# A change to a kernel

A Trainium2 kernel in raw Bass. Each change is traced through the code before it is run; then its result is given, and at the end why.

## The inputs

From the reference program:

~~~python
D_MODEL = 1024
BATCH = 1
SEQ = 512
DEPTH = 2
DEC_BATCH = 8
DEC_SEQ = 4
PAST_LEN = 256
PAGE_SIZE = 128
N_A = DEPTH // 2
N_B = DEPTH - N_A
RWKV_HEAD = 64
RWKV_H = D_MODEL // RWKV_HEAD
LORA_DECAY = 64
LORA_A = 64
LORA_V = 32
LORA_G = 160
GN_EPS = 64e-5
N_HEADS = 16
HEAD_DIM = 64
N_KV = 4
GROUP = N_HEADS // N_KV
CMP_STRIDE = 16
CMP_LEN = 2 * CMP_STRIDE
CMP_HID = 2 * HEAD_DIM
SEL_BLOCK = 64
N_SEL = 16
WINDOW = 512
Q_BLOCK = 64
QROW_BUDGET = 256
D_FF = 2816
RMS_EPS = 1e-6
NEG_INF = -1e30
FORCED_SCORE = 1e4
kernel_name = 'yoco_rwkv7_nsa_macaron_step'
RWKV_PARAMS = ('rw_mu', 'rw_w_rkv', 'rw_w0', 'rw_w1', 'rw_w2', 'rw_a0', 'rw_a1', 'rw_a2',
               'rw_g1', 'rw_g2', 'rw_k_k', 'rw_k_a', 'rw_r_k', 'rw_lnx_w', 'rw_lnx_b', 'rw_w_o')
~~~

The reference program's inputs, by name, type and shape:

~~~text
x_prompt: float32 [1, 512, 1024]
x_sample: float32 [8, 4, 1024]
cache_cs: float32 [20, 128, 4, 4, 64]
cache_win: float32 [8, 256, 2, 4, 64]
state_shift: float32 [1, 8, 1024]
state_wkv: float32 [1, 8, 16, 64, 64]
page_table: int32 [8, 2]
norm_g: float32 [2, 3, 1024]
ffn_w_in: float32 [2, 2, 1024, 5632]
ffn_w_out: float32 [2, 2, 2816, 1024]
rw_mu: float32 [1, 6, 1024]
rw_w_rkv: float32 [1, 3, 1024, 1024]
rw_w0: float32 [1, 1024]
rw_w1: float32 [1, 1024, 64]
rw_w2: float32 [1, 64, 1024]
rw_a0: float32 [1, 1024]
rw_a1: float32 [1, 1024, 64]
rw_a2: float32 [1, 64, 1024]
rw_g1: float32 [1, 1024, 160]
rw_g2: float32 [1, 160, 1024]
rw_k_k: float32 [1, 1024]
rw_k_a: float32 [1, 1024]
rw_r_k: float32 [1, 16, 64]
rw_lnx_w: float32 [1, 1024]
rw_lnx_b: float32 [1, 1024]
rw_w_o: float32 [1, 1024, 1024]
rw_v0: float32 [0, 1024]
rw_v1: float32 [0, 1024, 32]
rw_v2: float32 [0, 32, 1024]
kv_norm_g: float32 [1024]
kv_w: float32 [1024, 1536]
cmp_pos: float32 [2, 32, 64]
cmp_w1: float32 [2, 2048, 128]
cmp_w2: float32 [2, 128, 64]
b_w_in: float32 [1, 1024, 1072]
b_w_o: float32 [1, 1024, 1024]
final_g: float32 [1024]
~~~

## The kernel

This version passes the check below. Parts that the changes do not touch are left out, as marked.

~~~python
import math
from contextlib import ExitStack
import numpy as np
import concourse.bass as bass
from concourse import mybir
F32 = mybir.dt.float32
F32R = mybir.dt.float32r
I32 = mybir.dt.int32
ALU = mybir.AluOpType
ACT = mybir.ActivationFunctionType
AX = mybir.AxisListType.X
P = 128
D = 1024
DT = D // P
SEQ, DEC_B, DEC_T = 512, 8, 4
TOK = SEQ + DEC_B * DEC_T
HALF = TOK // 2
# ... lines 18 to 21 left out
NH, HD, NKV = 16, 64, 4
PAST, PAGE = 256, 128
# ... lines 24 to 28 left out
RMS_EPS, GN_EPS = 1e-6, 64e-5
# ... lines 30 to 43 left out
S_A, S_R, S_B, S_K, S_V, S_XR, S_XK = (i * SLOT for i in (1, 2, 3, 4, 5, 6, 7))
# ... lines 45 to 49 left out
CHB = S_XR
# ... lines 51 to 58 left out
ATAB = VTOK + 2560
# ... lines 60 to 82 left out
C_ID, C_ONE, C_BLK, C_HSEL, C_RESET = 0, 128, 256, 384, 512
C_MP = C_RESET + TOK
C_MD = C_MP + 9 * 64
C_I = C_MD + 5 * 32
C_SEQ = C_I + 64
C_PAR = C_SEQ + 8
(Q_G00, Q_G01, Q_G02, Q_G10, Q_G11, Q_G12, Q_KVN, Q_FIN, Q_MU, Q_W0, Q_A0, Q_KK, Q_KA, Q_RK, Q_LNW,
 Q_LNB) = (0, 1, 2, 3, 4, 5, 6, 7, 8, 14, 15, 16, 17, 18, 19, 20)
NPAR = 22
C_ALL = C_PAR + NPAR * 8
M_STRICT, M_INCL, M_LOW, M_UP = 0, 1, 2, 3
# ... lines 94 to 99 stand in the diff
def constants():
    c = np.zeros((P, C_ALL), np.float32)
    c[:, C_ID:C_ID + P] = np.eye(P)
    c[:, C_ONE:C_ONE + P] = 1.0
    same = (np.arange(P)[:, None] // HD) == (np.arange(P)[None, :] // HD)
    c[:, C_BLK:C_BLK + P] = same
    hs = np.zeros((P, DT, NH), np.float32)
    for ft in range(DT):
        hs[np.arange(P), ft, 2 * ft + np.arange(P) // HD] = 1.0
# ... lines 109 to 121 left out
    own = t // DEC_T == s // DEC_T
# ... lines 123 to 154 left out
class Steps:
    def __init__(self, engine, sem):
        self.engine, self.sem, self.n = engine, sem, 0
    def do(self, instruction):
        instruction.then_inc(self.sem, 1)
        self.n += 1
        return self.n
    def wait(self, n=None):
        self.engine.wait_ge(self.sem, self.n if n is None else n)
def program(nc, I, O):
    with ExitStack() as ctx:
        def sb(name, shape, dt=F32):
            return ctx.enter_context(nc.sbuf_tensor(name, shape, dt))
        def sem(name):
            return ctx.enter_context(nc.semaphore(name))
        base = -(-nc.sbuf_base // 32) * 32
# ... lines 171 to 177 stand in the diff
        hh, hl = split_at("hh", HH, FTA, TOK), split_at("hl", HL, FTA, TOK)
        wh, wl = split_at("wh", WH, 2, RAW), split_at("wl", WL, 2, RAW)
        const = sb("const", [P, C_ALL])
        sg = sb("sg", [P, 2, TOK])
        wc = sb("wc", [P, DT, 16])
        st = sb("st", [P, DT, HD])
        sm = sb("sm", [P, 2, 16])
        cbias = sb("cbias", [P, 4])
        ptab = sb("ptab", [1, DEC_B * NPG], I32)
        pst = ctx.enter_context(nc.psum_tensor("banks", [P, 8, 512], F32))
        def ar(off, *shape, p0=0, p1=P):
            n = 1
            for x in shape:
                n *= x
            v = arena[p0:p1, off:off + n]
            if len(shape) == 2:
                v = v.rearrange("p (a b) -> p a b", a=shape[0])
            elif len(shape) == 3:
                v = v.rearrange("p (a b c) -> p a b c", a=shape[0], b=shape[1])
            elif len(shape) == 4:
                v = v.rearrange("p (a b c d) -> p a b c d", a=shape[0], b=shape[1], c=shape[2])
            return v
# ... lines 200 to 203 left out
        blk = const[:, C_BLK:C_BLK + P]
        hsel = const[:, C_HSEL:C_HSEL + DT * NH].rearrange("p (f h) -> p f h", f=DT)
        reset = const[:, C_RESET:C_RESET + TOK]
        def par(q, ft):
            return const[:, C_PAR + q * 8 + ft:C_PAR + q * 8 + ft + 1]
        def halves(ap):
            return ap.rearrange("p (h c) -> p h c", h=2)
        def bank2(b):
            return pst[:, b:b + 2, 0:HALF]
# ... lines 213 to 215 left out
        t_a, t_r, t_b, t_k, t_v = (ar(x, DT, TOK) for x in (S_A, S_R, S_B, S_K, S_V))
        t_ar = ar(S_A, 2, DT, TOK)
        w_w1, w_a1, w_g1 = ar(LORA, DT, 64), ar(LORA + 512, DT, 64), ar(LORA + 1024, DT, 160)
        w_w2, w_a2 = ar(LORA + 2304, D, p1=64), ar(LORA + 3328, D, p1=64)
        gs = ar(GS, 2, TOK)
        shift0 = ar(SHIFT0, DT, DEC_B)
        w_g2a, w_g2b = ar(G2, D), ar(G2 + 1024, D, p1=32)
        expand = ar(G2 + 1024, D, p0=32, p1=48)
        bc = ar(BC, TOK, p0=32, p1=48)
        shifts = ar(BC + TOK, DT, 9)
        tmp = [ar(LORA + n * TOK, TOK) for n in range(8)]
# ... lines 227 to 233 stand in the diff
        kvT = ar(KV, 12, TOK)
        cmpT = ar(CMPT, 2, 2, CMPTOK)
        cw1 = ar(CW1, 2, 32, P)
        chid = ar(CSM, 4, 2, 160)
        cpos = ar(CSM + 1280, 2, 32, p1=64)
        cw2 = ar(CSM + 1344, 2, HD)
        cred = ar(CSM + 1472, 2, P, p1=64)
        ctmp = ar(CSM + 1728, 32, P, p1=64)
        kcmp = ar(TAIL, 2, 160)
        vcmp_p, vcmp_d = ar(TAIL + 320, 256, p1=32), ar(TAIL + 576, 256)
        v_slc, v_win, v_new = ar(VTOK, 4, 256), ar(VTOK + 1024, 4, 256), ar(VTOK + 2048, 2, 256, p1=32)
        kwin_c, kslc_c = ar(KWIN_C, DEC_B, 2, PAST), ar(KSLC_C, DEC_B * NPG, 2, PAGE)
        vslc_c, vwin_c = ar(VSLC_C, DEC_B * NPG, 256), ar(VWIN_C, DEC_B * NPG, 256)
# ... lines 247 to 264 left out
        oh_done, o_split, keys_kept, eps_set = sem("oh_done"), sem("o_split"), sem("keys_kept"), sem("eps_set")
# ... lines 266 to 275 left out
        temps_free, bonus_done, shifts_done, shift_out = (
            sem("temps_free"), sem("bonus_done"), sem("shifts_done"), sem("shift_out"))
        filled = [sem(f"buf{b}_filled") for b in range(4)]
        emptied = [sem(f"buf{b}_emptied") for b in range(4)]
        pe_order = sem("pe_order")
        al_ready, xt_ready, st_ready = sem("al_ready"), sem("xt_ready"), sem("st_ready")
        s0_in, um_ready, um_used, wkv_ready, wkv_out = (
            sem("s0_in"), sem("um_ready"), sem("um_used"), sem("wkv_ready"), sem("wkv_out"))
        dve_step, act_step, pool_step = sem("dve_step"), sem("act_step"), sem("pool_step")
        gn_sq, gn_root = sem("gn_sq"), sem("gn_root")
        expand_in, chid_zero = sem("expand_in"), sem("chid_zero")
        kv_done, kv_out, cache_cmp_in, cw_in, cprod, cred_done = (
            sem("kv_done"), sem("kv_out"), sem("cache_cmp_in"), sem("cw_in"), sem("cprod"), sem("cred_done"))
        cmp_mm, cmp_ev, win_out = sem("cmp_mm"), sem("cmp_ev"), sem("win_out")
        table_in, caches_in, vwin_in, att_in = sem("table_in"), sem("caches_in"), sem("vwin_in"), sem("att_in")
        vt_mm, vt_ev = sem("vt_mm"), sem("vt_ev")
# ... lines 292 to 300 left out
        g_p = sb("g_p", [P, 4, 48])
# ... lines 302 to 304 left out
        def _(sp):
# ... lines 306 to 329 left out
            for half in range(2):
                sp.dma_start(hT[:, 4 * half:4 * half + 4], I["x"][:, 4 * half:4 * half + 4])\
                    .then_inc(x_in[half], 16)
# ... lines 333 to 351 left out
            sp.wait_ge(win_out, 16 * (4 + DEC_B))
        @block.tensor
        def _(pe):
# ... lines 355 to 367 left out
            def times(bank, s, tile, ah, al, start, stop):
                w = slice(tile * P, (tile + 1) * P)
                for wt, a, first, last in ((wh, ah, start, False), (wh, al, False, False), (wl, ah, False, stop)):
                    for half in range(2):
                        ins = mm(pst[:, bank + half, 0:HALF], wt[:, s, w], a[:, half * HALF:(half + 1) * HALF],
# ... lines 373 to 407 left out
            def ffn(f, n):
                split_stage(f"inA{f}", xn_ready(n))
# ... lines 410 to 422 stand in the diff
                                              src[:, ft, half * HALF:(half + 1) * HALF],
                                              start=(ft == 0), stop=(ft == DT - 1))
                        last.then_inc(multiplied[s], 1)
            fills = [0, 0, 0, 0]
            def fill(b):
                if fills[b]:
                    pe.wait_ge(emptied[b], fills[b])
                fills[b] += 1
                return pst[:, 2 * b:2 * b + 2, :]
            def got(b):
                pe.wait_ge(emptied[b], fills[b])
# ... lines 434 to 530 left out
            for u in range(5):
# ... lines 532 to 557 left out
                if u < 4:
                    for q in range(2):
# ... lines 560 to 589 left out
                        last.then_inc(filled[0], 1)
# ... lines 591 to 600 left out
                        last.then_inc(filled[1], 1)
# ... lines 602 to 609 left out
                        last.then_inc(filled[2], 1)
                else:
                    pe.wait_ge(s0_in, 16)
# ... lines 613 to 617 left out
                    last.then_inc(filled[3], 1)
# ... lines 619 to 625 left out
                    last.then_inc(filled[1], 1)
# ... lines 627 to 630 left out
                    last.then_inc(filled[0], 1)
                    got(0)
                    buf = wide(fill(2))
# ... lines 634 to 637 left out
                    last.then_inc(filled[2], 1)
                    got(2)
                    buf = wide(fill(1))
                    for h in range(NH):
                        r, co = cols(h, 0, 32)
                        o = (h % 2) * 512 + (h // 2) * 64
                        f = slice(64 * (h % 2), 64 * (h % 2) + 64)
# ... lines 645 to 676 stand in the diff
                                      start=True, stop=True)
                        else:
                            mm(buf[:, half, 0:HALF], w_g2a[:, ft * P:(ft + 1) * P], gs[:, 0, t],
                               start=True, stop=False)
# ... lines 681 to 689 stand in the diff
            pe.wait_ge(xn_done, 2)
            project("kv", xn)
            for b in (0, 1):
                pe.wait_ge(taken[b], STAGES["kv"][0] + 3)
            pe.wait_ge(kv_done, 1)
            pe.wait_ge(cache_cmp_in, 16 * DEC_B * NPG)
# ... lines 696 to 818 left out
            def sample_values(u):
# ... lines 820 to 824 left out
                for x in range(2):
# ... lines 826 to 837 left out
                    mm(both(out), v_new[:, 0, c], both(pt[0:32, 5, :]), start=False, stop=False,
                       skip_group_check=True)
                    last = mm(both(out), v_new[:, 1, c], both(pt[0:32, 6, :]), start=False, stop=True,
                              skip_group_check=True)
# ... lines 842 to 863 left out
        def _(act):
# ... lines 865 to 882 left out
            def squares(name, n, tiles):
                k0 = STAGES[name][0]
                def finish(i, s):
                    act.wait_ge(taken[s], i + k0 + 1)
                    for m in range(tiles):
# ... lines 888 to 890 left out
                        act.activation(sg[:, x, :], hT[:, bass.ds(t, 1), :].rearrange("p o c -> p (o c)"),
                                       ACT.Square).then_inc(sq_done, 1)
# ... lines 893 to 899 stand in the diff
                        act.wait_ge(xr_done, splits * DT + ft + 1)
                        act.activation(xh[:, ft, :], xr[:, ft, :], ACT.Copy).then_inc(xh_done, 1)
            def ffn(f, n, following=None):
                def hidden(name, before):
                    k0 = STAGES[name][0]
                    def finish(i, s):
                        act.wait_ge(multiplied[s], i + k0 + 1)
                        act.wait_ge(hid_done[s], i + before)
                        act.activation(halves(sg[:, s, :]), bank2(4 * s), ACT.Silu).then_inc(gate_done[s], 1)
                        act.wait_ge(taken[s], i + k0 + 1)
                        act.activation(hh[:, bass.ds(2 * i + s, 1), :].rearrange("p o c -> p (o c)"),
                                       sg[:, s, :], ACT.Copy).then_inc(hid_hi[s], 1)
# ... lines 912 to 921 left out
            seen = [0, 0, 0, 0]
            def empty(b):
                seen[b] += 1
                act.wait_ge(filled[b], seen[b])
                return pst[:, 2 * b:2 * b + 2, :]
            def skip(*bs):
# ... lines 928 to 934 stand in the diff
                act.wait_ge(acc_step, ft)
                act.activation(sg[:, ft % 2, :], hT[:, ft, :], ACT.Square).then_inc(sq_done, 1)
# ... lines 937 to 940 left out
            for n, (fn, out) in enumerate(((ACT.Tanh, sg[0:64, 0, :]), (ACT.Copy, sg[0:64, 1, :]),
# ... lines 942 to 946 left out
                act.activation(halves(out), pst[0:m, 2 * n:2 * n + 2, 0:HALF], fn).then_inc(lora_act, 1)
# ... lines 948 to 956 left out
            for n in range(2 * pairs):
                s = n % 2
                act.wait_ge(multiplied[s], k0 + n // 2 + 1)
                for m in range(2):
                    ins = act.activation(halves(t_v[:, 2 * n + m, :]), bank2(4 * s + 2 * m), ACT.Copy)
                ins.then_inc(taken[s], 1)
            k0 = STAGES["rk"][0]
            for m in range(DT):
# ... lines 965 to 971 left out
                act.activation(EX, KP, ACT.Exp, scale=-DECAY).then_inc(exps_done, 1)
                act.wait_ge(multiplied[s], k0 + m // 2 + 1)
                act.activation(halves(KR), bank2(2), ACT.Copy)
                act.activation(halves(RR), bank2(0), ACT.Copy).then_inc(taken[s], 1)
                act.wait_ge(kkmax_done, m + 1)
                act.activation(SQ, SQ, ACT.Sqrt).then_inc(kkroot_done, 1)
            act.wait_ge(bonus_mm, DT)
            act.activation(halves(bc), pst[32:48, 6:8, 0:HALF], ACT.Copy).then_inc(bonus_done, 1)
# ... lines 980 to 982 left out
            for u in range(5):
                n = P if u < 4 else 32
                levels = LEVELS_P if u < 4 else LEVELS_D
                for b, dst in ((0, V_), (1, B_), (2, K_)):
                    act.activation(dst[0:n], flat(empty(b)[0:n]), ACT.Copy).then_inc(emptied[b], 1)
                skip(3, 0, 1, 2, 3)
                for x in range(len(levels)):
                    if u < 4:
                        act.activation(PP, flat(empty(0)), ACT.Copy).then_inc(emptied[0], 1)
                    else:
                        src = flat(empty(0)[0:32]).rearrange("p (a c) -> p a c", a=NH)[:, :, 0:32]
# ... lines 994 to 996 left out
                if u < 4:
                    for q in range(2):
                        r = slice(64 * q, 64 * q + 64)
                        act.activation(PP[r], flat(empty(3)[r]), ACT.Copy).then_inc(emptied[3], 1)
                        act.activation(UU[r], flat(empty(0)[r]), ACT.Copy).then_inc(emptied[0], 1)
                        t0 = u * P + 64 * q
                        buf = empty(1)
                        for p in range(2):
                            f = slice(64 * p, 64 * p + 64)
                            ins = act.activation(t_r[f, :, t0:t0 + 64],
                                                 buf[f, p, :].rearrange("p (f t) -> p f t", f=DT), ACT.Copy)
                        ins.then_inc(emptied[1], 1)
                        skip(2)
                else:
                    act.activation(PP[0:32], flat(empty(3)[0:32]), ACT.Copy).then_inc(emptied[3], 1)
                    buf = empty(1)
                    for p in range(2):
                        f = slice(64 * p, 64 * p + 64)
                        ins = act.activation(y0[f].rearrange("p f x t -> p (f x t)"), buf[f, p, :], ACT.Copy)
                    ins.then_inc(emptied[1], 1)
                    skip(0)
                    act.activation(UU[0:32], flat(empty(2)[0:32]), ACT.Copy).then_inc(emptied[2], 1)
                    skip(1)
# ... lines 1020 to 1032 stand in the diff
            ffn(1, 3)
            norm(3, None)
            k0, pairs, _ = STAGES["kv"]
            for n in range(2 * pairs):
                s = n % 2
                act.wait_ge(multiplied[s], k0 + n // 2 + 1)
                for m in range(2):
                    ins = act.activation(halves(kvT[:, 2 * n + m, :]), bank2(4 * s + 2 * m), ACT.Copy)
                ins.then_inc(taken[s], 1)
# ... lines 1042 to 1049 left out
            for kv in range(2):
                act.wait_ge(cmp_mm, 2 + kv)
                for p in range(2):
                    act.activation(chid[:, 2 * kv + p, :, 0:NBLK],
                                   pst[:, 2 * kv + p, 0:2 * NBLK].rearrange("p (x n) -> p x n", x=2),
                                   ACT.Gelu_apprx_tanh, bias=cbias[:, kv:kv + 1]).then_inc(cmp_ev, 1)
# ... lines 1056 to 1060 left out
            for n in range(10):
                act.wait_ge(vt_mm, n + 1)
                b = n % 4
                if n < 8:
                    dst, m = (v_slc, v_win)[n // 4][:, n % 4, :], P
                else:
                    dst, m = v_new[:, n - 8, :], 32
                act.activation(dst, pst[0:m, b, 0:256], ACT.Copy).then_inc(vt_ev, 1)
            act.wait_ge(kv_out, 16)
            split("inA2", 0, 0)
            for ft in range(DT):
                act.wait_ge(acc_step, EV * 4 + ft)
                act.activation(sg[:, ft % 2, :], hT[:, ft, :], ACT.Square).then_inc(sq_done, 1)
# ... lines 1074 to 1077 left out
            for n in range(2 * pairs):
# ... lines 1079 to 1082 left out
                for m in range(2):
                    ins = act.activation(halves(qT[:, 2 * n + m, :]), bank2(4 * s + 2 * m), ACT.Copy,
                                         scale=HD ** -0.5)
                ins.then_inc(taken[s], 1)
            act.wait_ge(gate_mm, 1)
            act.activation(halves(gT), pst[0:48, 0:2, 0:HALF], ACT.Sigmoid).then_inc(gate_sig, 1)
# ... lines 1089 to 1095 left out
            def exps(e):
# ... lines 1097 to 1099 left out
                for n, c in enumerate((slice(1024, 1024 + NCMP), slice(0, nk), slice(512, 512 + nk))):
                    ins = act.activation(s[:, c], s[:, c], ACT.Exp, bias=sm[:, x, 4 + n:5 + n],
# ... lines 1102 to 1115 left out
            for u in range(4):
# ... lines 1117 to 1119 left out
                for n, c in enumerate((slice(0, 128), slice(128, 416), slice(416, 704))):
                    ins = act.activation(s[:, c], s[:, c], ACT.Exp, bias=sm[:, x, 4 + n:5 + n],
# ... lines 1122 to 1141 left out
        def _(dve):
            own = Steps(dve, dve_step)
            do = own.do
# ... lines 1145 to 1170 left out
            def norm(n, q, splits=None, last=False):
                dve.wait_ge(root_done, n + 1)
                do(dve.reciprocal(sg[:, 1, :], sg[:, 0, :]))
                own.wait()
# ... lines 1175 to 1178 left out
                dst = xn if splits is None else xr
                for ft in range(DT):
                    ins = dve.scalar_tensor_tensor(out=dst[:, ft, :], in0=hT[:, ft, :], scalar=par(q, ft),
                                                   in1=sg[:, 1, :], op0=ALU.mult, op1=ALU.mult)
                    if last:
                        ins.then_inc(y_done, 1)
                    elif splits is not None:
                        ins.then_inc(xr_done, 1)
# ... lines 1187 to 1190 left out
                elif not last:
                    ins.then_inc(xn_done, 1)
# ... lines 1193 to 1209 left out
            def add(name, tiles, factor, n=None):
                k0 = STAGES[name][0]
                def finish(i, s):
                    dve.wait_ge(multiplied[s], i + (k0 + 1))
                    for m in range(tiles):
                        dst = hT[:, bass.ds((2 * i + s) * tiles + m, 1), :]\
                            .rearrange("p o (h c) -> p (o h) c", h=2)
                        ins = dve.scalar_tensor_tensor(out=dst, in0=bank2(4 * s + 2 * m), scalar=factor,
                                                       in1=dst, op0=ALU.mult, op1=ALU.add)
                    ins.then_inc(taken[s], 1)
# ... lines 1220 to 1223 left out
            seen = [0, 0, 0, 0]
            def empty(b):
                seen[b] += 1
                dve.wait_ge(filled[b], seen[b])
                return pst[:, 2 * b:2 * b + 2, :]
            def skip(*bs):
# ... lines 1230 to 1236 stand in the diff
            for ft in range(DT):
                sum_square(0, ft, ft % 2)
            split("inA0", 0, 0)
# ... lines 1240 to 1246 left out
            do(dve.tensor_tensor(xx[:, :, 1:SEQ], xn[:, :, 0:SEQ - 1], xn[:, :, 1:SEQ], ALU.subtract))
            do(dve.tensor_scalar(xx[:, :, 0:1], xn[:, :, 0:1], -1.0, None, ALU.mult))
            do(dve.tensor_tensor(dx[:, :, :, 1:DEC_T], dv[:, :, :, 0:DEC_T - 1], dv[:, :, :, 1:DEC_T], ALU.subtract))
# ... lines 1250 to 1252 left out
            own.wait()
            for c, dst in ((3, xs_w), (4, xs_a), (5, xs_g), (0, xs_r), (1, xs_k), (2, xs_v)):
                for ft in range(DT):
                    ins = dve.scalar_tensor_tensor(out=dst[:, ft, :], in0=xx[:, ft, :], scalar=par(Q_MU + c, ft),
                                                   in1=xn[:, ft, :], op0=ALU.mult, op1=ALU.add)
                ins.then_inc(xs_done, 1)
# ... lines 1259 to 1265 left out
            for m in range(DT):
# ... lines 1267 to 1277 left out
                own.wait()
                dve.tensor_tensor(SQ, KK_, KK_, ALU.mult).then_inc(kksq_done, 1)
                dve.wait_ge(kksum_done, m + 1)
                dve.tensor_scalar(halves(SQ), bank2(4), 1e-24, None, ALU.max).then_inc(kkmax_done, 1)
# ... lines 1282 to 1284 left out
                own.wait()
# ... lines 1286 to 1290 left out
                own.wait()
                do(dve.tensor_tensor(KK_, KK_, SQ, ALU.mult))
                own.wait()
# ... lines 1294 to 1300 left out
                dve.tensor_tensor(t_k[:, m, :], KP, EN, ALU.mult).then_inc(temps_free, 1)
# ... lines 1302 to 1309 left out
            for u in range(5):
# ... lines 1311 to 1320 left out
                dve.wait_ge(emptied[3], seen[3])
                do(dve.tensor_tensor(by_head(XT[0:n], c), by_head(ABT[0:n], c), mask(M_UP), ALU.mult))
                own.wait()
                dve.tensor_tensor(by_head(X_[0:n], c), by_head(X_[0:n], c), eye, ALU.add).then_inc(emptied[0], 1)
                dve.tensor_tensor(by_head(XT[0:n], c), by_head(XT[0:n], c), eye, ALU.add).then_inc(xt_ready, 1)
# ... lines 1326 to 1328 left out
                dve.wait_ge(emptied[0], seen[0])
                dve.wait_ge(xt_ready, u + 1)
                for x in range(len(levels)):
# ... lines 1332 to 1339 left out
                    if x < len(levels) - 1:
                        dve.wait_ge(emptied[1], seen[1])
                        dve.wait_ge(emptied[2], seen[2])
                if u < 4:
                    for q in range(2):
# ... lines 1345 to 1347 left out
                        dve.tensor_tensor(st[:], st[:], buf, ALU.add).then_inc(emptied[2], 1)
                        dve.wait_ge(emptied[2], seen[2])
                        w = wc[:, :, 2 * u + q:2 * u + q + 1].to_broadcast([P, DT, HD])
                        dve.tensor_tensor(st[:], st[:], w, ALU.mult).then_inc(st_ready, 1)
                        st_ready_n[0] += 1
                else:
                    skip(3)
                    dve.wait_ge(emptied[3], seen[3])
                    skip(1)
                    buf = flat(empty(0)[0:32]).rearrange("p (f k i) -> p k f i", f=DT, k=2)
                    pp = PP[0:32].rearrange("p (k f i) -> p k f i", k=2, f=DT)
                    for k in range(2):
# ... lines 1360 to 1365 stand in the diff
                        f = slice(64 * p, 64 * p + 64)
                        src = buf[f, p, :].rearrange("p (f t) -> p f t", f=DT)[:, :, 0:32]
# ... lines 1368 to 1373 stand in the diff
                        dve.wait_ge(emptied[b], seen[b])
                        w = wc[:, ft, 8:16].unsqueeze(2).to_broadcast([P, DEC_B, HD])
# ... lines 1376 to 1407 stand in the diff
            finish = add("wo", 2, 1.0, 2)
            with dve.Fori(0, STAGES["wo"][1]) as i:
# ... lines 1410 to 1412 left out
            dve.wait_ge(wkv_out, 32)
# ... lines 1414 to 1416 left out
            for kv in range(2):
                dve.wait_ge(cprod, kv + 1)
                dve.tensor_reduce(cred[:, kv, :], ctmp.rearrange("p s c -> p c s"), AX, ALU.add)\
# ... lines 1420 to 1435 left out
            own.wait()
            g0 = g_p[:, 0, :].rearrange("p (h c) -> p h c", c=3)[:, :, 0]
            dve.wait_ge(att_in, 16)
            dve.tensor_scalar(g0, g0, cbias[:, 2:3], None, ALU.mult).then_inc(gates_done, 1)
# ... lines 1440 to 1443 left out
            for x in range(2):
                for p in range(2):
                    f = slice(64 * p, 64 * p + 64)
                    src = qT[f, 4 * x:4 * x + 4, SEQ:TOK].rearrange("p g (b t) -> p g b t", t=DEC_T)
                    dst = qbd[f, x].rearrange("p b (x k g t) -> p x k g b t", x=2, k=2, g=4)[:, x, p]
                    for g in range(4):
                        ins = dve.tensor_copy(dst[:, g], src[:, g])
                    ins.then_inc(qbd_done, 1)
            E = 2 * DT * 4
            def bias_max(e):
# ... lines 1454 to 1461 left out
                for n, (c, bank, c0, w, t) in enumerate((
                        (1024, 4, 0, NCMP, 512 + qt * NCMP), (0, 2 * (e % 2), 0, nk, (3 - qt) * P),
                        (512, 2 * (e % 2) + 1, 0, nk, (3 - qt) * P))):
                    dve.tensor_tensor_reduce(s[:, c:c + w], pst[:, bank, c0:c0 + w], dh[:, t:t + w], 1.0, -3e38,
                                             ALU.add, ALU.max, sm[:, x, n:n + 1]).then_inc(score_taken, 1)
                dve.wait_ge(score_taken, 3 * e + 3)
                dve.tensor_scalar(sm[:, x, 4:7], sm[:, x, 0:3], -1.0, None, ALU.mult).then_inc(negmax, 1)
            def scale(e):
# ... lines 1470 to 1478 left out
                for n, c in ((1, slice(0, nk)), (2, slice(512, 512 + nk)), (0, slice(1024, 1024 + NCMP))):
                    ins = dve.tensor_scalar(s[:, c], s[:, c], sm[:, x, 8 + n:9 + n], None, ALU.mult)
# ... lines 1481 to 1494 left out
            for u in range(4):
# ... lines 1496 to 1518 left out
                own.wait()
                for n, c in enumerate((slice(0, 128), slice(128, 416), slice(416, 704))):
                    ins = dve.tensor_scalar(s[:, c], s[:, c], sm[:, x, 8 + n:9 + n], None, ALU.mult)
                ins.then_inc(p_ready, 1)
# ... lines 1523 to 1526 left out
            for x in range(2):
                for p in range(2):
                    f = slice(64 * p, 64 * p + 64)
                    src = pst[f, 4, :].rearrange("p (b x k g t) -> p x k g b t", b=DEC_B, x=2, k=2, g=4)[:, x, p]
                    dst = oT[f, 4 * x:4 * x + 4, SEQ:TOK].rearrange("p g (b t) -> p g b t", t=DEC_T)
                    for g in range(4):
                        ins = dve.tensor_copy(dst[:, g], src[:, g])
                    ins.then_inc(o_taken, 1)
# ... lines 1535 to 1545 left out
        def _(pool):
            own = Steps(pool, pool_step)
            pool.dma_start(const[:, 0:C_PAR], I["const"]).then_inc(const_in, 16)
            pool.dma_start(const[:, C_PAR:C_PAR + 21 * 8], I["params"]).then_inc(const_in, 16)
            for dst, src in ((w_w1, "w1"), (w_a1, "a1"), (w_g1, "g1"), (w_w2, "w2"), (w_a2, "a2"),
                             (shift0, "shift0")):
                pool.dma_start(dst, I[src]).then_inc(lora_in, 16)
# ... lines 1553 to 1562 left out
            for u in range(5):
                c, n, levels = (64, P, LEVELS_P) if u < 4 else (32, 32, LEVELS_D)
                if u == 4:
                    pool.wait_ge(filled[3], 4 * u + 2)
                    pool.dma_start(s0T, I["s_wkv"]).then_inc(s0_in, 16)
                for x in range(len(levels)):
                    pool.wait_ge(emptied[3], 4 * u + 1)
                    if u or x:
                        pool.wait_ge(filled[0], 9 * u + 2 + x if x else 9 * u - 2)
                    o = (C_MP if u < 4 else C_MD) + (M_UP + 1 + x) * c
                    m = const[0:n, o:o + c].unsqueeze(1).to_broadcast([n, NH, c])
                    al = AL[0:n].rearrange("p (a c) -> p a c", a=NH)[:, :, 0:c]
                    ab = ABT[0:n].rearrange("p (a c) -> p a c", a=NH)[:, :, 0:c]
# ... lines 1576 to 1594 stand in the diff
            pool.wait_ge(multiplied[0], k)
            pool.wait_ge(multiplied[1], k)
            pool.wait_ge(shift_out, 16)
# ... lines 1598 to 1605 left out
            with pool.Fori(0, DEC_B * NPG) as i:
                page = pool.value_load(ptab[0:1, bass.ds(i, 1)], min_val=0, max_val=I["pages"].shape[0] - 1)
                src = I["pages"][bass.ds(page, 1), :, 0:512].rearrange("o p (a t) -> p (o a) t", a=4)
                dst = cmpT.rearrange("p a b c -> p (a b) c")[:, :, bass.ds(SEQ + i * PAGE, PAGE)]
                pool.dma_start(dst, src).then_inc(cache_cmp_in, 16)
            pool.memset(chid[:, :, :, NBLK:NBLK + 1], 0.0).then_inc(chid_zero, 1)
            pool.wait_ge(cw_in, 64)
            for kv in range(2):
                if kv:
                    pool.wait_ge(cred_done, kv)
                pool.tensor_tensor(ctmp, cw1[0:64, kv], cpos[:, kv, :].unsqueeze(2).to_broadcast([64, 32, P]),
                                   ALU.mult).then_inc(cprod, 1)
# ... lines 1618 to 1635 left out
            pool.memset(sg[:].rearrange("p a b -> p (a b)")[:, 0:1024], 0.0).then_inc(qbd_zero, 1)
            pool.wait_ge(att_in, 32)
            def bias(hh):
                if hh >= 2:
                    pool.wait_ge(score_taken, 12 * (hh - 1))
                dst = ar(ATAB + T_DH + 640 * (hh % 2), 640)
# ... lines 1642 to 1678 left out
def kernel(**inputs):
# ... lines 1680 to 1685 left out
    const, expand, att, valid = constants()
# ... lines 1687 to 1722 left out
    in_map, I, O = {}, {}, {}
    for name, v in arrays.items():
        v = np.ascontiguousarray(v)
        in_map[f"in_{name}"] = v
        I[name] = nc.dram_tensor(f"in_{name}", v.shape, mybir.dt.from_np(v.dtype), kind="ExternalInput").ap()
    I["scratch"] = nc.dram_tensor("scratch", (DEC_B * DEC_T, 48), F32, kind="Internal").ap()
# ... lines 1729 to 1745 left out
~~~

## The check

Each version is built for the chip and then run in the instruction-level simulator with its race detector on. The run must end, and the outputs must be finite and agree with the reference within bounds. A version can fail by a data race, a semaphore race, a deadlock, NaN or inf, wrong values, a read of memory that it has not written, or a refusal by the build. The simulator fills memory that was never written with NaN and refuses most reads of bytes that still belong to an earlier tile.

## Change 1, to the kernel above

~~~diff
--- before.py
+++ after.py
@@ -94,6 +94,7 @@
 T_D0, T_DC, T_DH, T_DD = 0, 512, 640, 640 + 1280
 T_PT2 = T_DD + 1024
 LEVELS_P, LEVELS_D = (2, 4, 8, 16, 32), (2,)
+FILLS23 = (40, 19)
 def head_of(i, par):
     return (2 * (i // 4) + par) * 4 + i % 4
 SLOPES = [float(np.exp2(np.float32(-8.0 * (h + 1) / NH))) for h in range(NH)]
@@ -171,7 +172,7 @@
         arena = sb("arena", [P, ARENA])
         raw = sb("raw", [P, 2, RAW])
         acc = sb("acc", [P, TOK])
-        eps = sb("eps", [P, 1])
+        eps = sb("eps", [P, 2])
         def split_at(name, off, *shape):
             return nc.alloc_sbuf_tensor_at(name, [P, *shape], F32R, offset=base + 4 * off)
         xh, xl = split_at("xh", XH, DT, TOK), split_at("xl", XL, DT, TOK)
@@ -227,7 +228,7 @@
         EP, EN, EX, KR, KK_, SQ, KP, RR = tmp
         cb = [ar(CHB + n * 1024, 1024) for n in range(12)]
         V_, B_, K_, ABT, AKT, RBT, RKT, X_, XT, PP, AL, UU = cb
-        um = ar(CHB + 7 * 1024, 2, 2, 512, p1=32)
+        um = [ar(CHB + 7 * 1024, 2, 2, 512, p1=32), ar(CHB + 9 * 1024, 2, 2, 512, p1=32)]
         s0T = ar(S_B, DT, DEC_B, HD)
         y0 = ar(S_K, DT, 2, 32)
         kslc, kwin = ar(KEYS, 2, TOK), ar(KEYS + 2 * TOK, 2, TOK)
@@ -410,13 +411,15 @@
                 out_stage(f"outA{f}", FTA, f * FT // 2)
                 split_stage(f"inB{f}")
                 out_stage(f"outB{f}", FTB, f * FT // 2 + FTA // 2)
-            def project(name, src):
+            def project(name, src, ready=None):
                 k0, pairs, _ = STAGES[name]
                 with pe.Fori(k0, k0 + pairs) as k:
                     for s in range(2):
                         take(s, k)
                         for m in range(2):
                             for ft in range(DT):
+                                if ready and s == 0 and m == 0:
+                                    ready(ft)
                                 w = raw[:, s, (m * DT + ft) * P:(m * DT + ft + 1) * P]
                                 for half in range(2):
                                     last = mm(pst[:, 4 * s + 2 * m + half, 0:HALF], w,
@@ -645,32 +648,33 @@
                         mm(buf[f, o:o + 32], UU[r, o:o + 64], RBT[r, co], start=True, stop=False)
                         last = mm(buf[f, o:o + 32], V_[r, h * 64:h * 64 + 64], RKT[r, co], start=False, stop=True)
                     last.then_inc(filled[1], 1)
+                    got(1)
                     for ft in range(DT):
+                        buf = fill(ft % 2)
+                        for half in range(2):
+                            t = slice(half * HALF, (half + 1) * HALF)
+                            last = mm(buf[:, half, 0:HALF], blk, t_r[:, ft, t], start=True, stop=True)
+                        last.then_inc(filled[ft % 2], 1)
                         b = 2 + ft % 2
-                        pe.wait_ge(um_ready, ft + 1)
+                        pe.wait_ge(um_ready, 2 * ft + 2)
                         buf = fill(b)
-                        for p in range(2):
-                            h = 2 * ft + p
-                            f = slice(64 * p, 64 * p + 64)
-                            mm(buf[f, 0, :], B_[0:32, h * 64:h * 64 + 64], um[:, p, 0, :], start=True, stop=False)
-                            last = mm(buf[f, 0, :], K_[0:32, h * 64:h * 64 + 64], um[:, p, 1, :],
-                                      start=False, stop=True)
+                        for n, src in enumerate((B_, K_)):
+                            for p in range(2):
+                                h = 2 * ft + p
+                                f = slice(64 * p, 64 * p + 64)
+                                last = mm(buf[f, 0, :], src[0:32, h * 64:h * 64 + 64], um[ft % 2][:, p, n, :],
+                                          start=(n == 0), stop=(n == 1), skip_group_check=True)
                         last.then_inc(filled[b], 1)
             pe.wait_ge(expand_in, 16)
-            for step in range(4):
+            for step in range(1, 4):
                 for ft in range(DT):
                     b = ft % 4
-                    if step == 0 and ft == 0:
-                        for x in range(4):
-                            got(x)
                     if step == 1:
                         pe.wait_ge(gn_sq, ft + 1)
                     buf = fill(b)
                     for half in range(2):
                         t = slice(half * HALF, (half + 1) * HALF)
-                        if step == 0:
-                            last = mm(buf[:, half, 0:HALF], blk, t_r[:, ft, t], start=True, stop=True)
-                        elif step == 1:
+                        if step == 1:
                             last = mm(buf[:, half, 0:HALF], blk, t_a[:, ft, t], start=True, stop=True)
                         elif step == 2:
                             last = mm(buf[:, half, 0:HALF], expand[:, ft * P:(ft + 1) * P], bc[:, t],
@@ -681,9 +685,7 @@
                             last = mm(buf[:, half, 0:HALF], w_g2b[:, ft * P:(ft + 1) * P], gs[0:32, 1, t],
                                       start=False, stop=True)
                     last.then_inc(filled[b], 1)
-            for x in range(4):
-                got(x)
-            project("wo", t_r)
+            project("wo", t_r, lambda ft: pe.wait_ge(emptied[ft % 4], fills[ft % 4] - 1 + ft // 4))
             norm(2)
             ffn(1, 1)
             norm(3)
@@ -893,7 +895,7 @@
                 return finish
             def norm(n, splits):
                 act.wait_ge(sum_done, n + 1)
-                act.activation(halves(sg[:, 0, :]), bank2(0), ACT.Sqrt, bias=eps[:], scale=1.0 / D)\
+                act.activation(halves(sg[:, 0, :]), bank2(0), ACT.Sqrt, bias=eps[:, 0:1], scale=1.0 / D)\
                    .then_inc(root_done, 1)
                 if splits is not None:
                     for ft in range(DT):
@@ -928,7 +930,7 @@
                 for b in bs:
                     seen[b] += 1
             act.wait_ge(const_in, 32)
-            act.wait_ge(eps_set, 1)
+            act.wait_ge(eps_set, 2)
             for ft in range(DT):
                 if ft % 4 == 0:
                     act.wait_ge(x_in[ft // 4], 16)
@@ -1020,13 +1022,13 @@
                     for ft in range(DT):
                         skip(2 + ft % 2)
             for ft in range(DT):
-                skip(ft % 4)
-                act.wait_ge(emptied[ft % 4], seen[ft % 4])
+                skip(ft % 2)
+                act.wait_ge(emptied[ft % 2], seen[ft % 2])
                 act.activation(t_a[:, ft, :], t_r[:, ft, :], ACT.Square).then_inc(gn_sq, 1)
             for ft in range(DT):
-                skip(ft % 4)
-                act.wait_ge(emptied[ft % 4], seen[ft % 4])
-                act.activation(t_k[:, ft, :], t_k[:, ft, :], ACT.Sqrt).then_inc(gn_root, 1)
+                b = ft % 4
+                act.activation(halves(t_k[:, ft, :]), empty(b)[:, :, 0:HALF], ACT.Sqrt, bias=eps[:, 1:2],
+                               scale=1.0 / HD).then_inc(emptied[b], 1)
             plain("wo", squares("wo", 2, 2))
             split("inA1", 0, 0)
             norm(2, 1)
@@ -1230,7 +1232,8 @@
                 for b in bs:
                     seen[b] += 1
             dve.wait_ge(const_in, 32)
-            dve.memset(eps[:], RMS_EPS).then_inc(eps_set, 1)
+            dve.memset(eps[:, 0:1], RMS_EPS).then_inc(eps_set, 1)
+            dve.memset(eps[:, 1:2], GN_EPS).then_inc(eps_set, 1)
             clear(0)
             do(dve.tensor_scalar(const[:, C_PAR + 21 * 8:C_PAR + 22 * 8],
                                  const[:, C_PAR + Q_KA * 8:C_PAR + Q_KA * 8 + 8], -1.0, 1.0, ALU.mult, ALU.add))
@@ -1360,6 +1363,21 @@
                         ins = dve.tensor_tensor(pp[:, k], pp[:, k], buf[:, k], ALU.add)
                     ins.then_inc(emptied[0], 1)
                     skip(2)
+                    def build_v(ft):
+                        if ft >= DT:
+                            return
+                        if ft >= 2:
+                            dve.wait_ge(filled[2 + ft % 2], FILLS23[ft % 2] + ft // 2)
+                        seq = const[0:32, C_SEQ:C_SEQ + DEC_B].unsqueeze(2).to_broadcast([32, DEC_B, HD])
+                        for p in range(2):
+                            h = 2 * ft + p
+                            ins = dve.tensor_tensor(
+                                um[ft % 2][:, p, 1, :].rearrange("p (b i) -> p b i", b=DEC_B),
+                                V_[0:32, h * 64:h * 64 + 64].unsqueeze(1).to_broadcast([32, DEC_B, HD]), seq,
+                                ALU.mult)
+                        ins.then_inc(um_ready, 1)
+                    dve.wait_ge(emptied[2], FILLS23[0])
+                    build_v(0)
                     dve.wait_ge(emptied[1], seen[1])
                     buf = empty(1)
                     for p in range(2):
@@ -1368,6 +1386,13 @@
                         ins = dve.tensor_tensor(t_r[f, :, SEQ:TOK], src, y0[f, :, 1, :], ALU.add)
                     ins.then_inc(emptied[1], 1)
                     for ft in range(DT):
+                        buf = empty(ft % 2)[:, :, 0:HALF]
+                        if ft == 0:
+                            dve.wait_ge(emptied[1], seen[1] - 1)
+                        dve.scalar_tensor_tensor(out=halves(t_r[:, ft, :]), in0=buf, scalar=-1.0 / HD,
+                                                 in1=halves(t_r[:, ft, :]), op0=ALU.mult, op1=ALU.add)\
+                           .then_inc(emptied[ft % 2], 1)
+                        build_v(ft + 1)
                         b = 2 + ft % 2
                         buf = empty(b)[:, 0, :].rearrange("p (b i) -> p b i", b=DEC_B)
                         dve.tensor_tensor(s0T[:, ft], s0T[:, ft], buf, ALU.add).then_inc(emptied[b], 1)
@@ -1376,32 +1401,22 @@
                         dve.tensor_tensor(s0T[:, ft], s0T[:, ft], w, ALU.mult).then_inc(wkv_ready, 1)
             first_seen = list(seen)
             for ft in range(DT):
-                buf = empty(ft % 4)[:, :, 0:HALF]
-                dve.scalar_tensor_tensor(out=halves(t_r[:, ft, :]), in0=buf, scalar=-1.0 / HD,
-                                         in1=halves(t_r[:, ft, :]), op0=ALU.mult, op1=ALU.add)\
-                   .then_inc(emptied[ft % 4], 1)
-            for ft in range(DT):
-                buf = empty(ft % 4)[:, :, 0:HALF]
-                dve.tensor_scalar(halves(t_k[:, ft, :]), buf, 1.0 / HD, GN_EPS, ALU.mult, ALU.add)\
-                   .then_inc(emptied[ft % 4], 1)
-            for ft in range(DT):
+                skip(ft % 4)
                 dve.wait_ge(gn_root, ft + 1)
                 do(dve.reciprocal(t_k[:, ft, :], t_k[:, ft, :]))
-                dve.wait_ge(emptied[ft % 4], first_seen[ft % 4] + 1 + ft // 4)
                 own.wait()
-                do(dve.tensor_tensor(t_r[:, ft, :], t_r[:, ft, :], t_k[:, ft, :], ALU.mult))
-                own.wait()
-                do(dve.tensor_scalar(t_r[:, ft, :], t_r[:, ft, :], par(Q_LNW, ft), par(Q_LNB, ft),
-                                     ALU.mult, ALU.add))
+                do(dve.scalar_tensor_tensor(out=t_r[:, ft, :], in0=t_r[:, ft, :], scalar=par(Q_LNW, ft),
+                                            in1=t_k[:, ft, :], op0=ALU.mult, op1=ALU.mult))
             for ft in range(DT):
                 buf = empty(ft % 4)[:, :, 0:HALF]
                 do(dve.tensor_tensor(halves(t_a[:, ft, :]), halves(t_v[:, ft, :]), buf, ALU.mult))
                 own.wait()
-                dve.tensor_tensor(t_r[:, ft, :], t_r[:, ft, :], t_a[:, ft, :], ALU.add)\
+                dve.scalar_tensor_tensor(out=t_r[:, ft, :], in0=t_r[:, ft, :], scalar=par(Q_LNB, ft),
+                                         in1=t_a[:, ft, :], op0=ALU.add, op1=ALU.add)\
                    .then_inc(emptied[ft % 4], 1)
             for ft in range(DT):
                 buf = empty(ft % 4)[:, :, 0:HALF]
-                dve.wait_ge(emptied[ft % 4], first_seen[ft % 4] + 5 + ft // 4)
+                dve.wait_ge(emptied[ft % 4], first_seen[ft % 4] + 3 + ft // 4)
                 dve.tensor_tensor(halves(t_r[:, ft, :]), halves(t_r[:, ft, :]), buf, ALU.mult)\
                    .then_inc(emptied[ft % 4], 1)
             clear(2)
@@ -1576,19 +1591,17 @@
                     pool.tensor_tensor(al, ab, m, ALU.mult).then_inc(al_ready, 1)
             pool.wait_ge(st_ready, 9)
             pool.dma_start(O["p_wkv"], st[:]).then_inc(wkv_out, 16)
-            pool.wait_ge(emptied[2], 40)
+            pool.wait_ge(emptied[2], FILLS23[0])
+            seq = const[0:32, C_SEQ:C_SEQ + DEC_B].unsqueeze(2).to_broadcast([32, DEC_B, HD])
             for ft in range(DT):
-                if ft:
-                    f = ft - 1
-                    pool.wait_ge(filled[2 + f % 2], (20 if f % 2 else 41) + f // 2)
+                if ft >= 2:
+                    pool.wait_ge(filled[2 + ft % 2], FILLS23[ft % 2] + ft // 2)
                 for p in range(2):
-                    h, o = 2 * ft + p, p * 512 + ft * 64
-                    seq = const[0:32, C_SEQ:C_SEQ + DEC_B].unsqueeze(2).to_broadcast([32, DEC_B, HD])
-                    for n, src in enumerate((UU[0:32, o:o + 64], V_[0:32, h * 64:h * 64 + 64])):
-                        dst = um[:, p, n, :].rearrange("p (b i) -> p b i", b=DEC_B)
-                        own.do(pool.tensor_tensor(dst, src.unsqueeze(1).to_broadcast([32, DEC_B, HD]), seq, ALU.mult))
-                own.wait()
-                pool.sem_inc(um_ready, 1)
+                    o = p * 512 + ft * 64
+                    ins = pool.tensor_tensor(um[ft % 2][:, p, 0, :].rearrange("p (b i) -> p b i", b=DEC_B),
+                                             UU[0:32, o:o + 64].unsqueeze(1).to_broadcast([32, DEC_B, HD]), seq,
+                                             ALU.mult)
+                ins.then_inc(um_ready, 1)
             pool.wait_ge(wkv_ready, DT)
             pool.dma_start(O["s_wkv"], s0T).then_inc(wkv_out, 16)
             k = end_of("wo")
~~~

### Trace

1. Hunks in diff order.
 - `FILLS23 = (40, 19)` is added, and `eps` becomes [P, 2].
 - `um` becomes two 2048-word buffers at CHB+7·1024 and CHB+9·1024.
 - `project` takes a `ready(ft)` hook for s=0, m=0.
 - PE at u=4 adds `got(1)`, a mean matmul into buffer ft%2 and a state matmul into buffer 2+ft%2 behind `um_ready >= 2ft+2`.
 - The PE step loop loses step 0 and both `got` loops, and "wo" gets the hook.
 - ACT: `eps` gets columns, `eps_set` is waited at 2, the squares wait on buffers 0/1, and the root reads PSUM and increments `emptied[b]`.
 - DVE: a second memset, `build_v`, the mean subtraction inside the state loop, fused group-norm operations and renumbered waits.
 - Pool builds only the U halves.

2. Eps. Two DVE memsets each increment `eps_set`, and ACT waits for 2. Both columns are written before `eps[:, 0:1]` or `eps[:, 1:2]` is read. Growth is 4 bytes per partition, so no space sum is needed.

3. Does `um[1]` overlap live data? Slots 9 and 10 of `cb` are PP and AL, while UU is slot 11. `um[0]` covers X_ and XT, as before. At u=4, UU is copied by `act.activation(UU[0:32], flat(empty(2)[0:32]), ...)`, which increments `emptied[2]`. Both builders wait for `emptied[2] >= 40`, so the producer of UU has passed and UU itself is outside the new buffer. The overlap closes there.

4. Are 40 and 19 the right bases? The removed code waited `41` on buffer 2 for f=0 and `20` on buffer 3 for f=1, so the prior fills are 40 and 19. For ft=2 the new wait is filled[2] >= 41, the consumer of ft=0. For ft=3 it is filled[3] >= 20. For ft=7 it is filled[3] >= 22, the consumer of ft=5. Reuse of each `um` buffer is guarded.

5. Can PE pass `um_ready` early? Pool and DVE each contribute one increment per ft. At ft=0 Pool may post ft=0 and ft=1 with no wait between, reaching 2. The V half of ft=0 is nevertheless issued by DVE before the operation that posts `emptied[1]`, and `got(1)` waits for that post. The Trainium skill describes the VectorE queue as strict FIFO. At ft=1 the wanted value is 4. Pool can post ft=0, 1 and 2 (the last after filled[2]=41), and DVE can have posted only `build_v(0)`: 3+1=4. `build_v(1)` comes after DVE's ft=0 mean subtraction, which PE does not wait for at ft=1. So the count does not name its increments. This is a possible semaphore race; whether it is hit depends on Pool's two ft=2 products finishing before DVE's V products.

6. Mean subtraction. DVE updates the decode columns of `t_r` and increments `emptied[1]`; PE's `got(1)` precedes the first mean matmul, whose `filled[0]` DVE then awaits. The read after write is ordered through PE. ACT's square for ft waits on `emptied[ft % 2]` with its running `seen`, incremented by the subtraction for that ft. PE's step 1 matmul waits `gn_sq >= ft+1`. These close.

7. State matmuls. Both halves p of one bank use start on n=0 and stop on n=1. The halves are on partitions 0–63 and 64–127, thus different quadrants, and the skill's PSUM page makes zero regions per bank and quadrant. The interleave of the two groups does no harm.

8. Variance path, producer side. The old ACT line ended
 `act.activation(t_k[:, ft, :], t_k[:, ft, :], ACT.Sqrt).then_inc(gn_root, 1)`.
 The new one ends
 `scale=1.0 / HD).then_inc(emptied[b], 1)`.
 It reads PSUM and writes SBUF on ScalarE, which is legal. Its counter is now `emptied[b]`, twice per buffer over ft 0..7.

9. Variance path, consumer side. Who increments `gn_root` now? DVE has
 `skip(ft % 4)` followed by the unchanged context line `dve.wait_ge(gn_root, ft + 1)`.
 The new-side hunk length of 22 lines counts out only with that line kept. No added line contains `then_inc(gn_root, 1)`. In the printed code `gn_root` otherwise appears only where it is declared. At ft=0 DVE waits for `gn_root >= 1` with the value at 0; ft=7 would want 8.

10. What the stall does to the others. ACT drains all eight variance fills through `emptied[b]`. PE goes on to step 2 and fills buffers 0 to 3 for ft 0..3. At ft=4 `fill(0)` waits for the emptying of ft=0, which DVE posts only after its `gn_root` loop. PE stops; ACT stops in "wo" for want of `taken[0]`; Pool stops at `multiplied[0] >= k`. No engine can release DVE.

11. DVE numbering further on. After `first_seen` each buffer has 2 variance, 2 expand and 2 gate fills. The gate loop waits `first_seen + 3 + ft//4`, i.e. the expand addition of the same ft. The numbers agree, though they come after the stall.

12. Hook for "wo". At ft=0 it asks `emptied[0] >= fills[0] - 1`, which covers the ft=0 gate product. The matmul then writes banks 0 and 1, where the ft=4 gate fill may still await DVE. `take` is left out, so an extra wait there cannot be read. This is a second possible race, but the point lies beyond PE's halt in step 10.

13. Weighing. The `gn_root` wait has lost its only printed increment and stops every schedule that reaches it. The `um_ready` count comes earlier in time but goes wrong only if Pool overtakes DVE, or if the detector objects to the mixed increments. The certain fault ranks above it; the bank reuse in "wo" is not reached. The forecast is a deadlock, DVE waiting for `gn_root >= 1`, with a semaphore race on `um_ready` as the alternative.

Verdict before the run: it deadlocks (chance of passing: 3 in 100).

### Result

The version failed with a semaphore race.

~~~text
SemaphoreRace: DVE (I-15253) increments semaphore 165:um_ready from 3 to 4 and is not ordered after PE (I-6327)'s wait for it >= 2, which can be met by Pool (I-17632) (incremented it to 2) and also by this update: on hardware the wait may pass after either.
~~~

## Trying a fix

Step 5 clears PE's wait `um_ready >= 2` at ft=0, yet the message names it. Pool's ft=0 and ft=1 products alone reach 2. `build_v(0)` makes 3, and DVE's 3 to 4 is `build_v(1)`, which follows `filled[0]` of the mean matmul that PE issues before that wait. It is ordered neither after the wait nor after Pool's increments. `2 * ft + 2` on one shared semaphore set it off. A repair can count each builder separately; delaying either one would lose the overlap. Two faults lie behind: `gn_root` has no printed increment (step 9), so DVE should wait on `emptied`, and the "wo" hook lets PE write banks 0 and 1 while DVE may still read the ft=4 gate product (step 12).

~~~diff
--- before.py
+++ after.py
@@ -285,4 +285,5 @@
         dve_step, act_step, pool_step = sem("dve_step"), sem("act_step"), sem("pool_step")
         gn_sq, gn_root = sem("gn_sq"), sem("gn_root")
+        um_v = sem("um_v")
         expand_in, chid_zero = sem("expand_in"), sem("chid_zero")
         kv_done, kv_out, cache_cmp_in, cw_in, cprod, cred_done = (
@@ -657,5 +658,6 @@
                         last.then_inc(filled[ft % 2], 1)
                         b = 2 + ft % 2
-                        pe.wait_ge(um_ready, 2 * ft + 2)
+                        pe.wait_ge(um_ready, ft + 1)
+                        pe.wait_ge(um_v, ft + 1)
                         buf = fill(b)
                         for n, src in enumerate((B_, K_)):
@@ -686,5 +688,5 @@
                                       start=False, stop=True)
                     last.then_inc(filled[b], 1)
-            project("wo", t_r, lambda ft: pe.wait_ge(emptied[ft % 4], fills[ft % 4] - 1 + ft // 4))
+            project("wo", t_r, lambda ft: pe.wait_ge(emptied[ft % 4], fills[ft % 4]))
             norm(2)
             ffn(1, 1)
@@ -1376,5 +1378,5 @@
                                 V_[0:32, h * 64:h * 64 + 64].unsqueeze(1).to_broadcast([32, DEC_B, HD]), seq,
                                 ALU.mult)
-                        ins.then_inc(um_ready, 1)
+                        ins.then_inc(um_v, 1)
                     dve.wait_ge(emptied[2], FILLS23[0])
                     build_v(0)
@@ -1403,5 +1405,5 @@
             for ft in range(DT):
                 skip(ft % 4)
-                dve.wait_ge(gn_root, ft + 1)
+                dve.wait_ge(emptied[ft % 4], seen[ft % 4])
                 do(dve.reciprocal(t_k[:, ft, :], t_k[:, ft, :]))
                 own.wait()
~~~

Each builder's semaphore now has one incrementing engine, so every later increment follows the counted ones. DVE's wait after `skip(ft % 4)` counts ACT's root for that ft, and the hook waits for the last gate product in each buffer before its banks are reused. The new risks are one more semaphore and faults in left-out lines, above all in `take`. Pool now signals only its second product, which rests on its in-order queue. The counts agree, so a pass is likely. Chance of passing: 80 in 100.

The patched version passed the check.

The run confirms the patched version as a whole (not run on a chip); the `gn_root` and "wo" edits were not tested alone. Separate counts cure the fault. The hook gives up some overlap: at ft=1 to 3 it waits for gate products 5 to 7, whose banks the `s == 0`, `m == 0` matmuls do not write. "Pool now signals only its second product" is no effect of the patch: change 1 did that. Nor does the message show that "`build_v(0)` makes 3": Pool's ft=1 product may have made it, with `build_v(0)` earlier; the step from 3 to 4 is `build_v(1)` either way.

## Why change 1 failed

By the checker's rule, where every increment is 1 as here, an increment that a wait does not count must be ordered after the wait or after the counted increments. Before the change Pool alone posted, once per ft after `own.wait()`. The chip would be harmed too, by the code's arithmetic (not run): V0 and V1 make 2 while U0 is unfinished; at ft=1, U0, U1, U2 and V0 make 4 without V1.

The trace in hindsight. Step 13 ranked wrongly. It said that the `um_ready` count "goes wrong only if Pool overtakes DVE, or if the detector objects to the mixed increments", and put the stall above it. The second condition is what happened, and at ft=0 the count can also go wrong with DVE ahead of Pool.

Step 5 found the semaphore but cleared ft=0 after counting only Pool's two posts and `build_v(0)`. It never asked whether `build_v(1)` could precede PE's wait; the `filled[0]` that PE posts just before it shows that it can. The ft=1 count, 3+1=4, was right. But the report did not depend on Pool's ft=2 products, as the end of that step has it: they come after the wait that the message names.

The `gn_root` finding in steps 8 to 10 holds in the printed code, but no run reached it alone; the patched version waits on `emptied[ft % 4]` instead. Step 12's reuse of banks 0 and 1 is real by the printed bank numbers unless the left-out `take` waits for it, and it too was not run alone; the patched hook asks for `fills[ft % 4]`.

To carry over. When increments that are not ordered among themselves share one semaphore that is waited on by total, list every increment that can precede each wait, including the next iteration's. If the wait can be met by the intended increments and also by a mix that lacks one of them, it is already a semaphore race, and it can be reported before a certain deadlock later in the program.
